# A change to a kernel

A Trainium2 kernel in raw Bass. Each change is traced through the code before it is run; then its result is given, and at the end why.

## The inputs

From the reference program:

~~~python
D_MODEL = 2048
BATCH = 1
SEQ = 256
DEPTH = 1
MIX_WIDTH = D_MODEL
ATTN_WIDTH = MIX_WIDTH // 2
CONV_WIDTH = MIX_WIDTH - ATTN_WIDTH
N_HEADS = 8
HEAD_DIM = ATTN_WIDTH // N_HEADS
QK_DIM = HEAD_DIM // 2
CONV_K = 3
D_FF = ((8 * D_MODEL + 3 * 256 - 1) // (3 * 256)) * 256
N_BUCKETS = 32
MAX_DISTANCE = 128
Q_BLOCK = 128
NORM_EPS = 1e-6
SUBLN_EPS = 1e-5
IN_COLS = 3 * ATTN_WIDTH + 3 * CONV_WIDTH
N_META = 16
HEAD_DIM_2 = 64
RWKV_HEADS = 16
RWKV_WIDTH = RWKV_HEADS * HEAD_DIM_2
FOX_HEADS = 16
FOX_WIDTH = FOX_HEADS * HEAD_DIM_2
DECAY_LORA = 96
AAA_LORA = 96
GATE_LORA = 256
D_FF_2 = -(-8 * D_MODEL // (3 * 256)) * 256
RMS_EPS = 1e-6
GN_EPS = 64e-5
ATTN_SCALE = HEAD_DIM_2 ** -0.5
RWKV_SPLITS = (RWKV_WIDTH, 2 * RWKV_WIDTH, 3 * RWKV_WIDTH,
               3 * RWKV_WIDTH + DECAY_LORA, 3 * RWKV_WIDTH + DECAY_LORA + AAA_LORA)
RWKV_COLS = 3 * RWKV_WIDTH + DECAY_LORA + AAA_LORA + GATE_LORA
FOX_SPLITS = (FOX_WIDTH, 2 * FOX_WIDTH, 3 * FOX_WIDTH)
def setup_inputs(seed=0):
    out = dict(first_inputs(seed))
    for name, value in second_inputs(seed + 1).items():
        if name != "x":
            out[name + "_2"] = value
    return out
def setup_inputs(seed=0):
    import zlib
    import numpy as np
    out = dict(_drawn_inputs(seed))
    spreads = {}
    factors = {'lambda_q1': 3.548,
     'lambda_q2': 56.63,
     'norm1_g_2': 2.999,
     'rwkv_w2_2': 8.0,
     'rwkv_a0_2': 7.363,
     'rwkv_k_k_2': 64.0,
     'rwkv_k_a_2': 5.288,
     'rwkv_gn_w_2': 30.381,
     'rwkv_gn_b_2': 64.0,
     'fox_q_norm_g_2': 8.0,
     'fox_k_norm_g_2': 8.0,
     'norm2_g_2': 8.0}
    for name, (base, spread) in spreads.items():
        noise = np.random.default_rng([zlib.crc32(name.encode()), seed]).standard_normal(out[name].shape)
        drawn = base * np.exp(spread * noise) if base else spread * noise
        out[name] = __import__('jax').numpy.asarray(drawn.astype(out[name].dtype))
    for name, factor in factors.items():
        out[name] = (out[name] * factor).astype(out[name].dtype)
    return out
~~~

## The kernel

This version passes the check below. Parts that the changes do not touch are left out, as marked.

~~~python
import itertools
import math
from contextlib import ExitStack
import numpy as np
import concourse.bass as bass
from concourse import mybir
P = 128
D = 2048
SEQ = 256
META = 16
TOK = META + SEQ
KT = D // P
# ... lines 13 to 29 left out
SIDE_BANK = 6
# ... lines 31 to 33 left out
MASKED = -1e30
# ... lines 35 to 43 left out
def constants():
    p = np.arange(P)
    parts = {}
# ... lines 47 to 84 left out
    parts["line_mask"] = np.tile(np.where(dist >= 0, 0.0, MASKED), (P, 1))
# ... lines 86 to 96 left out
    def did(self, step):
        self.next += 1
        assert self.steps[step] == self.next, (step, self.steps[step], self.next)
        return self.sem, 1
    def after(self, step):
        return self.sem, self.steps[step]
class Linear:
    def __init__(self, iters, units, first_unit, first_tile, tiles_per_iter):
        self.iters, self.units = iters, units
        self.u0, self.t0, self.tiles = first_unit, first_tile, tiles_per_iter
# ... lines 107 to 111 left out
def transformer_pair_kernel(nc, a, out, table_at):
    ctx = ExitStack()
    with ctx:
        sb = lambda name, shape, dt=F32: ctx.enter_context(nc.sbuf_tensor(name, shape, dt))
        sem = lambda name: ctx.enter_context(nc.semaphore(name))
# ... lines 117 to 126 left out
        rstd = sb("rstd", [P, TOK])
        inv = sb("inv", [P, TOK])
# ... lines 129 to 138 left out
        psum = ctx.enter_context(nc.psum_tensor("psum", [P, 8, 512], F32))
# ... lines 140 to 156 left out
        X = slice(META, TOK)
        def cols(w, kt0, col, step, width=UNIT_C):
            v = w.rearrange("(k p) n -> p k n", p=P)
            def src(i):
                c = bass.ds(col + step * i, width) if step else slice(col, col + width)
# ... lines 162 to 166 left out
        def rows(w, col):
            v = w.rearrange("(i k p) n -> p i k n", p=P, k=UNIT_K)
            def src(i):
                return v[:, bass.ds(i, 1), :, col:col + UNIT_C].rearrange("p i k n -> p (i k) n")
# ... lines 171 to 178 left out
        plan = [
            ("w_in", 6, [cols(w_in, k, 0, UNIT_C) for k in full], 4),
            ("conv", 24, tiles_of(w_in, CONV_BLOCKS), 1),
# ... lines 182 to 185 left out
            ("rkv", 6, [cols(w_in2, k, 0, UNIT_C) for k in full], 4),
            ("lora", 1, [cols(w_in2, k, 3072, 0, 448) for k in full], 4),
            ("fox", 24, tiles_of(w_in2, [FOX0 + P * n for n in range(24)]), 1),
            ("gates", 32, tiles_of(w_in2, [GATE0 + P * n for n in range(32)]), 1),
# ... lines 190 to 194 left out
        L, u, t, d, n_side = {}, 0, 0, 0, 0
# ... lines 196 to 207 left out
        L["rkv"].unrolled = 6
        L["lora"].extra = [cols(w_in2, k, GATE0 - LANES, 0, 64) for k in full]
        L["lora"].width = UNIT_C
# ... lines 211 to 216 left out
        acc_free = sem("acc_free")
# ... lines 218 to 227 left out
        def wait(eng, s, value):
            if not isinstance(value, int) or value > 0:
                eng.wait_ge(s, value)
        def stream_sp(lin):
            n = len(lin.units)
            def body(i):
                for s, src in enumerate(lin.units):
                    u = lin.u0 + n * i + s
# ... lines 236 to 247 left out
        def unit_hi(lin, i, s, halves=range(2)):
            n, wd = len(lin.units), lin.width
            u = lin.u0 + n * i + s
            nc.scalar.wait_ge(raw_ready[s % RAW], 16 * (lin.u0 // RAW + (n // RAW) * i + s // RAW + 1))
# ... lines 252 to 258 left out
        def unit_lo(lin, i, s, halves=range(2)):
            n, wd = len(lin.units), lin.width
            u = lin.u0 + n * i + s
# ... lines 262 to 267 left out
        def products(dst, w1, w0, k, tok, first, last, wide=False):
            pe, n = nc.tensor, tok.stop - tok.start
            if wide:
                both_parts = act[:, :, k, tok]
                pe.matmul(dst.rearrange("p (h n) -> p h n", h=2), w1, both_parts, start=first, stop=False,
# ... lines 273 to 275 left out
            pe.matmul(dst, w1, act_hi[:, k, tok], start=first, stop=False, skip_group_check=True)
            pe.matmul(dst, w1, act_lo[:, k, tok], start=False, stop=False, skip_group_check=True)
            return pe.matmul(dst, w0, act_hi[:, k, tok], start=False, stop=last, skip_group_check=True)
        def unit_mm(lin, i, s, tiles, k0, tok, start, stop, first_of_bank=None, back=3, bank_wait={},
                    by_k=None, mid={}):
            pe = nc.tensor
            u = lin.u0 + len(lin.units) * i + s
            def begin(m, place):
                if start and place is not None and place >= 0:
                    wait(pe, acc_free, lin.t0 + lin.tiles * i + place - back)
                    if m in bank_wait:
                        pe.wait_ge(*bank_wait[m])
            if by_k is not None:
                for k in range(UNIT_K):
# ... lines 290 to 292 left out
                    for m, (dst, c, wd, place) in enumerate(tiles):
# ... lines 294 to 296 left out
                        mm = products(dst, w1, w0, k0 + k, tok, start and k == 0,
                                      stop and k == UNIT_K - 1, lin in wide)
# ... lines 299 to 305 left out
            for m, (dst, c, wd, place) in enumerate(tiles):
# ... lines 307 to 309 left out
                for k in range(UNIT_K):
                    w1, w0 = w_hi[:, s % 2, k, c:c + wd], w_lo[:, s % 2, k, c:c + wd]
                    first = start and k == 0 and (first_of_bank is None or first_of_bank[m])
                    mm = products(dst, w1, w0, k0 + k, tok, first, stop and k == UNIT_K - 1, lin in wide)
# ... lines 314 to 317 left out
        def wait_tile(lin, i, g, m):
            if m == 3:
                size = len(lin.units) * 4 // max(lin.tiles, 4)
                nc.vector.wait_ge(unit_used, lin.u0 + len(lin.units) * i + size * (g + 1))
# ... lines 322 to 326 left out
        def run_hooks(hooks, i, s):
            if isinstance(i, int):
                for f in list(hooks.get((i, s), ())) + list(hooks.get(s, ()) if i == 0 else ()):
                    f()
        def stream_act(lin, hooks={}, after_unit={}, made=0):
            def body(i):
                for s in range(len(lin.units)):
                    run_hooks(hooks, i, s)
                    if not isinstance(i, int) or i > 0 or s >= made:
# ... lines 336 to 340 left out
        def stream_dve(lin, evac, hooks={}, made=0, ahead=None, apart=()):
            n, groups = len(lin.units), lin.tiles // 4
            size = n // groups
            def body(i):
                for s in range(n):
                    run_hooks(hooks, i, s)
                    if not isinstance(i, int) or (i > 0 or s >= made) and (i, s) not in apart:
                        unit_lo(lin, i, s)
                    if s % size == 0:
# ... lines 350 to 352 left out
                        elif not isinstance(i, int) or i > 0:
                            evac(i - 1, groups - 1)
                run_hooks(hooks, i, n)
            repeat(nc.vector, lin.iters, body, lin.unrolled)
            if ahead:
                ahead()
            evac(lin.iters - 1, groups - 1)
        def stream_pe(lin, tok, hooks={}, widths=(P,) * 4, ks=None, made=0, bank_wait={}, by_k=None,
# ... lines 361 to 368 stand in the diff
                        continue
                    g, k = divmod(s, size)
                    c = np.cumsum((0,) + widths)
                    bank = first_bank(lin, i, g)
                    tiles = [(psum[0:widths[m], bank + m, 0:ntok], int(c[m]), widths[m], 4 * g + m)
                             for m in range(4)]
                    if lin.extra:
                        tiles = [(psum[0:96, 4, 0:ntok], UNIT_C - 96, 96, -1)] + tiles
                    k0 = ks[s] if ks else UNIT_K * k
                    apart = lin in by_turns or bank and lin is L["w_in"]
                    unit_mm(lin, i, s, tiles, k0, tok, k == 0, k == size - 1, back=7 if apart else 3,
                            mid=mid.get((i, s) if isinstance(i, int) else None, {}),
                            bank_wait=bank_wait.get((i, s) if isinstance(i, int) else None, {}),
                            by_k=by_k if isinstance(i, int) and i == 0 and g == 0 else None)
# ... lines 383 to 388 stand in the diff
                return 4
            if lin not in by_turns:
                return 0
            return 4 * (1 - (g if lin.tiles == 8 else i % 2))
# ... lines 393 to 397 left out
        def side_sp(*lins):
            for lin in lins:
                for u in range(lin.u0, lin.u1):
                    nc.sync.wait_ge(lo_ready, 2 * (u - RAW + 1))
                    nc.sync.dma_start(side_view(w_raw, u % RAW, 0, KT), lin.units[0](u - lin.u0)) \
                        .then_inc(raw_ready[u % RAW], 16)
        def side_count(lin, u):
            return lin.s0 + u - lin.u0
# ... lines 406 to 409 left out
        def side_hi(first, lin, u, n):
            if n == 0:
                nc.scalar.wait_ge(raw_ready[u % RAW], 16 * (u // RAW + 1))
            if n == 3 or u < first + 2:
# ... lines 414 to 423 left out
        def side_mm(lin, u, q, tok):
            pe, t = nc.tensor, u - lin.u0
            if q == 0:
                pe.wait_ge(acc_free, lin.t0 + t - 1)
            if q % 2 == 0:
                pe.wait_ge(*quarter_ready(side_lo_ready, lo_ready, lin, u, q // 2))
            hi, lo = side_view(w_hi, u % 2, 0, KT), side_view(w_lo, u % 2, 0, KT)
            dst = psum[:, SIDE_BANK + t % 2, 0:tok.stop - tok.start]
            for k in (2 * q, 2 * q + 1):
                pe.matmul(dst, hi[:, k], act_hi[:, k, tok], start=k == 0, stop=False,
                          skip_group_check=True)
                pe.matmul(dst, hi[:, k], act_lo[:, k, tok], start=False, stop=False,
                          skip_group_check=True)
                mm = pe.matmul(dst, lo[:, k], act_hi[:, k, tok], start=False, stop=k == KT - 1,
                               skip_group_check=True)
            if q == 7:
                mm.then_inc(unit_used, 1)
# ... lines 441 to 450 stand in the diff
            u, q = (u + 1, 3) if q == 0 else (u + 2, q - 1)
            return units[u] + (q,) if u < len(units) else None
        def side_units(lins):
            return [(lin, u) for lin in lins for u in range(lin.u0, lin.u1)]
        def side_act(*lins):
            units = side_units(lins)
            for n in range(7):
                side_hi(lins[0].u0, *units[n // 4], n % 4)
                if n == 3:
                    yield
            for n in range(4 * len(units)):
                nxt = side_next(units, n)
                if nxt:
                    side_hi(lins[0].u0, *nxt)
                yield
                yield
        def side_dve(*parts):
            units = side_units([lin for lin, evac in parts])
            evacs = {lin.u0: evac for lin, evac in parts}
# ... lines 470 to 473 left out
            for n in range(4 * len(units)):
                lin, u = units[n // 4]
                if n % 4 == 0 and n:
                    nc.vector.wait_ge(unit_used, u)
                    lin, u = units[n // 4 - 1]
                    evacs[lin.u0](u - lin.u0)
# ... lines 480 to 486 left out
            evacs[lin.u0](u - lin.u0)
        def beside(side):
            def go(n=None):
                while n != 0 and next(side, "end") != "end":
                    n = n and n - 1
            return go
        def ready_beside(side):
            next(side)
            return beside(side)
# ... lines 496 to 502 left out
        def down_act(lin, act_base):
            def body(i, slot):
                if isinstance(i, int) and i == 0:
                    nc.scalar.wait_ge(unit_used, lin.u0 - 3)
                    nc.scalar.wait_ge(hid_done, hid_ready(lin)[1] - L["ffn"].iters + 1)
                else:
                    nc.scalar.wait_ge(unit_used, lin.u0 + 4 * (i - 1))
                    nc.scalar.wait_ge(*hid_ready(lin))
                nc.scalar.activation(act_hi[:, 4 * slot:4 * slot + 4, X], hid[:, bass.ds(4 * i, 4), :],
# ... lines 512 to 515 left out
        def down_lo(lin, act_base, i, slot):
            nc.vector.wait_ge(act_hi_ready, act_base + i + 1)
            nc.vector.tensor_tensor(act_lo[:, 4 * slot:4 * slot + 4, X],
                                    hid[:, bass.ds(4 * i, 4), :],
# ... lines 520 to 524 left out
        def down_dve(lin, act_base, last=lambda s: None):
            def body(i, slot):
                if not isinstance(i, int) or i > 0:
                    down_lo(lin, act_base, i, slot)
                for s in range(1, 4):
                    unit_lo(lin, i, s)
                    if isinstance(i, int) and i == lin.iters - 1:
# ... lines 532 to 535 left out
        def down_pe(lin, lo_base, before_last=lambda s: None):
            def body(i, slot):
                nc.tensor.wait_ge(act_lo_ready, lo_base + i + 1)
                first = isinstance(i, int) and i == 0
                last = isinstance(i, int) and i == lin.iters - 1
                for s in range(4):
                    if first and s < 2:
                        nc.tensor.wait_ge(acc_free, lin.t0 - 2 + 2 * s)
# ... lines 544 to 546 left out
                    unit_mm(lin, i, s, tiles, 4 * slot, X, first, last, [True, False] * 2)
# ... lines 548 to 554 left out
        def hid_ready(lin):
            return hid_done, (L["ffn"].iters if lin is L["down"] else 2 * L["ffn"].iters)
        def take_tiles(lin, i, g, dst, op1=None):
            for m in range(4):
                wait_tile(lin, i, g, m)
                nc.vector.tensor_tensor(dst(m), psum[:, first_bank(lin, i, g) + m, 0:SEQ], rstd[:, X],
                                        ALU.mult).then_inc(acc_free, 1)
        scaled = sem("scaled")
        def add_halves(lin, i, g, dst):
            for m in range(4):
                wait_tile(lin, i, g, m)
                nc.vector.tensor_reduce(dst(m), psum[:, first_bank(lin, i, g) + m]
                                        .rearrange("p (h n) -> p n h", h=2), AX, ALU.add) \
                    .then_inc(acc_free, 1)
        def ffn_evac(lin, q):
            n = lin.iters * q
            by_token = rstd[:, X].unsqueeze(1).broadcast_to([P, 4, SEQ])
            def evac(i, g):
                part = up_n if g else gate_n
                add_halves(lin, i, g, lambda m: part[:, m])
                nc.vector.wait_ge(acc_free, lin.t0 + 8 * i + 4 * g + 4)
                nc.vector.tensor_tensor(part, part, by_token, ALU.mult) \
                    .then_inc(scaled, 1)
                if g == 1:
                    nc.vector.wait_ge(silu_done, n + i + 1)
                    nc.vector.wait_ge(scaled, 2 * (n + i + 1))
                    nc.vector.tensor_tensor(hid[:, bass.ds(4 * i, 4), :], gate_s, up_n, ALU.mult) \
# ... lines 582 to 592 left out
        sum_sq = sb("sum_sq", [P, TOK])
        def norm_inv(name, tok, bank=4):
            n = tok.stop - tok.start
            def f():
                nc.vector.wait_ge(mean_done, NORM[name] + 1)
                nc.vector.tensor_scalar(inv[:, tok], psum[:, bank, 0:n], 1.0 / D, RMS_EPS,
                                        ALU.mult, ALU.add).then_inc(var_done, 1)
                nc.vector.wait_ge(var_done, NORM[name] + 1)
                nc.vector.reciprocal(inv[:, tok], inv[:, tok]).then_inc(inv_done, 1)
            return f
        def norm_rstd(name, tok):
            def f():
                nc.scalar.wait_ge(inv_done, NORM[name] + 1)
                nc.scalar.activation(rstd[:, tok], inv[:, tok], ACT.Sqrt).then_inc(rstd_done, 1)
            return f
        ACT_BASE, LO_BASE, at, at_lo = {}, {}, 0, 0
        for n in ("w_in", "w_out", "ffn", "down", "rkv", "branch", "w_o", "ffn2", "down2"):
# ... lines 610 to 613 left out
        def parts_free(name, k):
            if name in PREV:
                nc.scalar.wait_ge(unit_used, L[PREV[name]].u1 - 3 + k // 4)
            elif name == "rkv":
                nc.scalar.wait_ge(unit_used, L["down"].u1)
            elif name == "branch":
                last = side_count(L["gates"], L["gates"].u1 - 1)
                if k < 12:
                    nc.scalar.wait_ge(side_used, 3 * last + k // 4 + 1)
                else:
                    nc.scalar.wait_ge(unit_used, L["gates"].u1)
        def part_hi(name, src, k, tok, gain=None):
            if k % 4 == 0:
                parts_free(name, k)
            nc.scalar.activation(act_hi[:, k, tok], src, ACT.Copy,
                                 scale=1.0 if gain is None else gain).then_inc(act_hi_ready, 1)
        def part_lo(name, src, k, tok, gain=None):
            nc.vector.wait_ge(act_hi_ready, ACT_BASE[name] + k + 1)
            hi = act_hi[:, k, tok].bitcast(F32)
            if gain is None:
# ... lines 634 to 659 left out
        class GroupNorm:
            def __init__(self, nth, tok, squares=None, parts=None, bank=4):
                self.nth, self.tok, self.bank = nth, tok, bank
                self.squares, self.parts = (SQ, n_part) if squares is None else (squares, parts)
# ... lines 664 to 666 left out
            def group_part(self, g):
# ... lines 668 to 672 left out
                v.tensor_tensor(self.parts[:, g, 0:n], one[:, 0], one[:, 1], ALU.add).then_inc(group_sum, 1)
            def group_mean(self):
                n = self.tok.stop - self.tok.start
                for g in range(4):
                    nc.tensor.wait_ge(group_sum, 4 * self.nth + g + 1)
                    mm = nc.tensor.matmul(psum[:, self.bank, 0:n], ones[:, :], self.parts[:, g, 0:n],
                                          start=g == 0, stop=g == 3)
                mm.then_inc(mean_done, 1)
        class Post(GroupNorm):
# ... lines 682 to 685 left out
            def square(self, g):
                nc.scalar.wait_ge(acc_free, self.t0 + 4 * g + 4)
# ... lines 688 to 693 left out
            def square_last(self):
                for k in range(12, KT):
                    nc.scalar.wait_ge(acc_free, self.t0 + k + 1)
# ... lines 697 to 718 left out
            def rstd(self):
                nc.vector.wait_ge(post_std, self.q + 1)
                nc.vector.reciprocal(rstd[:, X], inv[:, X]).then_inc(post_rstd, 1)
# ... lines 722 to 772 left out
        def copy_tiles(lin, i, g, dst):
            for m in range(4):
                wait_tile(lin, i, g, m)
                nc.vector.tensor_copy(dst(m), psum[:, m, 0:SEQ]).then_inc(acc_free, 1)
# ... lines 777 to 803 left out
        def start_sp():
            sp = nc.sync
            sp.dma_start(meta_in[0:META], a["meta_tokens_2"]).then_inc(s_meta, 16)
# ... lines 807 to 887 left out
        def start_pe_lines(n):
            pe = nc.tensor
            if n == 0:
                pe.wait_ge(s_line, 32)
                pe.wait_ge(acc_free, L["w_in"].t0 + 8)
# ... lines 893 to 993 left out
        def mixer_pe(side):
# ... lines 995 to 997 left out
            pe.wait_ge(acc_free, L["w_in"].t1)
# ... lines 999 to 1063 left out
        def mixer_act(side):
# ... lines 1065 to 1124 left out
            s.activation(rstd[:, X], inv[:, X], ACT.Sqrt).then_inc(*at_act.did("crstd"))
# ... lines 1126 to 1130 left out
        def mixer_dve(side):
# ... lines 1132 to 1183 left out
            def conv(*tiles):
                for j in tiles:
                    v.wait_ge(*at_act.after(("y", j)))
                    for tap in (1, 2):
                        if tap == 2:
                            v.wait_ge(*at_dve.after(("conv1", j)))
                        v.scalar_tensor_tensor(out=gc_t[:, j, tap:SEQ], in0=hc_t[:, j, 0:SEQ - tap],
                                               scalar=va(W_CONV + CT * (2 - tap) + j),
                                               in1=gc_t[:, j, tap:SEQ], op0=ALU.mult, op1=ALU.add) \
                            .then_inc(*at_dve.did((f"conv{tap}", j)))
            def by_gate(n):
                c = slice(2 * n, 2 * n + 2)
                v.wait_ge(acc_free, L["conv"].t0 + 16 + 2 * n + 2)
# ... lines 1197 to 1199 left out
            conv(0, 1, 2)
# ... lines 1201 to 1206 left out
            conv(3)
# ... lines 1208 to 1216 left out
            conv(4, 5)
            side(4)
            conv(6, 7)
# ... lines 1220 to 1238 left out
            v.tensor_scalar(inv[:, X], psum[:, 5, 0:SEQ], 1.0 / 1024, RMS_EPS, ALU.mult, ALU.add) \
                .then_inc(*at_dve.did("cvar"))
            v.wait_ge(*at_dve.after("cvar"))
            v.reciprocal(inv[:, X], inv[:, X]).then_inc(*at_dve.did("cinv"))
            v.wait_ge(*at_act.after("crstd"))
            for j0 in (0, 4):
                for j in range(j0, j0 + 6):
                    if j < j0 + 4:
                        v.scalar_tensor_tensor(out=hc_t[:, j], in0=gb_t[:, j], scalar=va(G_CONV + j),
                                               in1=rstd[:, X], op0=ALU.mult, op1=ALU.mult) \
# ... lines 1249 to 1253 left out
        def conv_evac(t):
# ... lines 1255 to 1257 left out
            nc.vector.tensor_tensor(dst, psum[:, SIDE_BANK + t % 2, 0:SEQ], rstd[:, X], ALU.mult) \
                .then_inc(acc_free, 1)
            if CT <= t < 2 * CT:
                nc.vector.wait_ge(acc_free, L["conv"].t0 + t + 1)
# ... lines 1262 to 1266 left out
        def mixer_pool():
# ... lines 1268 to 1272 left out
            for h in range(H):
# ... lines 1274 to 1276 left out
                src = bass.AP(tensor=line.tensor, offset=line.offset + P - 1,
                              ap=[[SEQ + P - 1, P], [1, SEQ]])
                g.dma_start(bias[:, h % 2], src).then_inc(bias_loaded[h % 2], 16)
        def stream_sp_first(lin):
            with nc.sync.Fori(1, lin.iters) as i:
                for n, src in enumerate(lin.units):
                    wait(nc.sync, lo_ready, 2 * (lin.u0 + len(lin.units) * i + n - RAW + 1))
                    nc.sync.dma_start(w_raw[:, n % RAW, :, :], src(i)).then_inc(raw_ready[n % RAW], 16)
        def down_sp(lin):
            def body(i):
                for s, src in enumerate(lin.units):
                    w = src(i)
                    nc.sync.wait_ge(lo_ready, 2 * (lin.u0 + 4 * i + s - RAW + 1))
# ... lines 1290 to 1292 left out
        def down_copy(lin, s):
            for m in range(4 * s, 4 * s + 4):
# ... lines 1295 to 1298 left out
                nc.vector.tensor_copy(f_out[:, m], down_out(m)).then_inc(acc_free, 1)
        ALL = slice(0, TOK)
        PIECES = [slice(0, META), slice(META, META + P), slice(META + P, TOK)]
        BLOCK2_IN = ("rkv", lambda k: vb(G_N1 + k), ALL)
        def take(lin, i, g, dst, tok, widths=(P,) * 4):
            n = tok.stop - tok.start
            for m in range(4):
                wait_tile(lin, i, g, m)
                w = widths[m]
                nc.vector.tensor_tensor(dst(m)[0:w], psum[0:w, first_bank(lin, i, g) + m, 0:n],
                                        rstd[0:w, tok], ALU.mult) \
                    .then_inc(acc_free, 1)
        ZP = TOK + 1
        z = area(0, 28, ZP)
        at0 = 28 * ZP
# ... lines 1314 to 1319 left out
        mh = [slice(32 * h, 32 * h + META) for h in range(2)]
# ... lines 1321 to 1341 left out
        def zt(n):
            return z[:, n, 1:ZP]
# ... lines 1344 to 1346 left out
        rw_dve_steps = ["zero", "om"] + [("z", n) for n in range(24)] + ["ones_row"]
# ... lines 1348 to 1359 left out
        for j in range(8):
            rw_dve_steps += [(n, j) for n in ["ld", "a", "t1", "kf", "kkn", "rk", "b", "bh", "kh", "ah", "rh",
                                              "bv"] + INV_DVE
                             + ["x0", "u0", "s0", "sh1", "x1", "u1", "sd", "s1", "sh2", "x2", "u2",
# ... lines 1364 to 1379 left out
        for j in range(8):
            rw_pe_steps += [(n, j) for n in ["sums", "bonus", "toks", "gram"] + PE_INV
                            + ["x0", "u0", "s0", "x1", "u1", "y1s1", "x2", "u2", "y2"]]
            rw_pe_steps += [(n, j + 1) for n in ("logits", "kkspread") if j < 7] + [("yc", j)]
        rw_pe_steps += ["ysum"] + [("out", j) for j in range(8)]
        rd, ra, rp = (Order(sem(n), s) for n, s in (("rwkv_dve", rw_dve_steps), ("rwkv_act", rw_act_steps),
                                                    ("rwkv_pe", rw_pe_steps)))
        fox_dram = nc.dram_tensor("fox_rows", [24, P, TOK], F32, kind="Internal").ap()
# ... lines 1388 to 1401 stand in the diff
            def slices(j):
                b, c = j % 2, slice(j * P, (j + 1) * P)
                if j >= 2:
                    g.wait_ge(*rp.after(("logits", j - 2)))
# ... lines 1406 to 1408 left out
            def gate_slices(j):
                b, c = j % 2, slice(j * P, (j + 1) * P)
# ... lines 1411 to 1421 left out
            for t in range(24):
# ... lines 1423 to 1425 left out
                g.wait_ge(acc_free, L["fox"].t0 + t + 1)
                g.dma_start(fox_dram[t], fox_stage[t % 4]).then_inc(spilled[t % 4], 16)
# ... lines 1428 to 1443 left out
        def rwkv_pe(side):
# ... lines 1445 to 1454 left out
            def front(j):
# ... lines 1456 to 1465 left out
                pe.matmul(psum[:, 1, 0:TOK], a2s[0:LORA, b], z[0:LORA, 25, 1:ZP], start=True, stop=True) \
# ... lines 1467 to 1476 left out
            for j in range(8):
# ... lines 1478 to 1495 left out
                hs = [slice(h * RHD, (h + 1) * RHD) for h in range(2)]
                for n, src in enumerate((bh[:, 0:META], kh[:, 0:META], zt(16 + j)[:, 0:META])):
# ... lines 1498 to 1504 left out
                for c in range(2):
                    t0, t1 = META + c * P, META + c * P + 64
# ... lines 1507 to 1515 left out
                for n, src in enumerate((kh, bh)):
                    for h, r in enumerate(hs):
                        mm = pe.matmul(psum[mh[h], 4, n * META:(n + 1) * META], src[r, 0:META],
                                       ar[r, 0, 0:META], start=True, stop=True)
# ... lines 1520 to 1578 left out
                pe.matmul(psum[:, 1, 0:RHD], inv_m_all[:, 0:2].rearrange("p n t -> p (n t)"), xs[:, 0],
                          start=True, stop=True) \
                    .then_inc(*rp.did(("u0", j)))
                side(1)
                pe.wait_ge(*rd.after(("u0", j)))
# ... lines 1584 to 1658 left out
        def shifted(n):
            rows = rows_of(n)
            nc.scalar.wait_ge(acc_free, L["rkv"].t0 + n + 1)
            if n == 0:
                nc.scalar.wait_ge(*rd.after("zero"))
# ... lines 1664 to 1668 left out
        def lerp(n):
            v, rows = nc.vector, rows_of(n)
            v.wait_ge(*ra.after(("zm", n)))
            v.scalar_tensor_tensor(out=z[0:rows, n, 1:ZP], in0=z[0:rows, n, 1:ZP],
                                   scalar=om[0:rows, n:n + 1], in1=shifts[n % 3][0:rows],
# ... lines 1674 to 1680 stand in the diff
        def lerps(f, i, s):
            some = lambda ns: [lambda n=n: f(n) for n in ns]
            t = 4 * (i - 1)
            at = lambda s: s if i == 6 else (i, s)
# ... lines 1685 to 1690 left out
        def rwkv_act(side):
# ... lines 1692 to 1708 left out
            s.activation(tw[0:LORA, :], z[0:LORA, 24, 1:ZP], ACT.Tanh).then_inc(*ra.did("tanh"))
            s.activation(sg, z[:, 26:28, 1 + META:ZP], ACT.Sigmoid).then_inc(*ra.did("sigm"))
# ... lines 1711 to 1715 left out
            for j in range(8):
                PEA = lambda n: rp.after((n, j))
                s.wait_ge(*PEA("logits"))
                s.activation(ld[0:META, 0], psum[0:META, 0, 0:P], ACT.Tanh, scale=0.5)
# ... lines 1720 to 1728 left out
                s.activation(to_mid, psum[:, 3, META:META + P + 1:P], ACT.Exp, scale=-1.0)
                s.activation(from_mid, psum[:, 4, META - 1:META + P:P], ACT.Exp) \
# ... lines 1731 to 1773 left out
            s.activation(y_sq, z[:, 0:8, 1 + META:ZP], ACT.Square).then_inc(*ra.did("ysq"))
# ... lines 1775 to 1781 left out
            side(16)
            s.wait_ge(*rd.after("yinv"))
            s.activation(rows_kk[:, 0:SEQ], rows_kk[:, 0:SEQ], ACT.Sqrt).then_inc(*ra.did("yr"))
            side(16)
# ... lines 1786 to 1791 stand in the diff
            v.tensor_scalar(half_a0[:, :], vec[:, 1, V_A0:V_A0 + 8], 0.5, None, ALU.mult)
            for n in range(24, 28):
                lerp(n)
            v.memset(gm, 0.0).then_inc(*rd.did("gm_zero"))
# ... lines 1796 to 1802 left out
            for j in range(8):
# ... lines 1804 to 1807 left out
                v.tensor_scalar(ld[0:META, 0], ld[0:META, 0], 0.5, 0.5, ALU.mult, ALU.add)
# ... lines 1809 to 1845 left out
                def both_sizes(h, meta=True):
                    hc = slice(2 * h, 2 * h + 2)
# ... lines 1848 to 1861 left out
                for h in heads:
                    gram_mask(0, h).then_inc(*D_(("gram", h)))
                    if h:
                        for n in heads:
                            ins = v.tensor_tensor(gm0[mh[n], :, mh[n]],
                                                  psum[mh[n], 4, 0:2 * META].rearrange("p (n t) -> p n t", n=2),
                                                  mask[mh[n], mh[n]].unsqueeze(1).broadcast_to([META, 2, META]),
# ... lines 1869 to 1916 left out
                v.wait_ge(*PEA("u0"))
                v.tensor_copy(us[0:PAIR, 0], psum[0:PAIR, 1, 0:RHD]) \
                    .then_inc(*D_("u0"))
# ... lines 1920 to 1955 left out
                v.tensor_copy(zt(j)[:, META:TOK], psum[:, 3, 0:SEQ]).then_inc(*D_("yc"))
# ... lines 1957 to 1966 left out
            for j in range(8):
                yj = zt(j)[:, META:TOK]
# ... lines 1969 to 1972 left out
                v.scalar_tensor_tensor(out=yj, in0=yj, scalar=vb(V_GNB + j), in1=zt(16 + j)[:, META:TOK],
# ... lines 1974 to 1980 left out
        V_ROWS = 16 * ZP
        fsq = [area(28 * ZP, 8, TOK), area(V_ROWS, 8, TOK)]
        at0 = V_ROWS
        fs_s = [place(2, META + P + TOK) for _ in range(2)]
        fwm = place(2, SEQ)
        assert at0 <= 24 * ZP
# ... lines 1987 to 1995 left out
        qn = [inv[:, 0:SEQ], tab[:, table_at["head_sum"][0]:table_at["head_center"][1]]]
        kn = [scan_tab[:, 768:768 + TOK], sum_sq]
        c_rows = sem("c_rows")
        vt = lam_in[:, :, :].rearrange("p a b -> p (a b)").rearrange("p (a b) -> p a b", a=2)
        N1, N2 = META + P, TOK
        fr = slice(32, 32 + LANES)
# ... lines 2002 to 2016 left out
        qk_rows = (slice(0, LANES), slice(32, 32 + LANES))
        def fox_dve_f():
            v = nc.vector
            v.tensor_tensor(flk[fr], psum[fr, 4, 0:TOK], rstd[fr, :], ALU.mult).then_inc(*fd.did("f1"))
# ... lines 2021 to 2035 left out
        def fox_dve(side):
# ... lines 2037 to 2040 left out
            v.tensor_copy(lft[0:META, 0:1], psum[0:META, 1, 0:LANES].unsqueeze(1))
# ... lines 2042 to 2196 left out
        def fox_pe(side):
# ... lines 2198 to 2218 left out
            for j in range(8):
                for n, rows in enumerate((slice(0, 32), qk_rows[1])):
# ... lines 2221 to 2227 left out
            def values(j):
# ... lines 2229 to 2232 left out
                pe.transpose(psum[0:META, 2, 2 * P:3 * P], fv[:, j, PIECES[0]], ident) \
                    .then_inc(*fp.did(("v", j)))
            for j in range(9):
# ... lines 2236 to 2260 left out
                for h in range(2):
                    w1, w2 = fs[:, h, 0:N1], fs[:, h, N1:]
                    pe.transpose(psum[:, h, 0:P], w1[:, META:N1], ident)
                    pe.transpose(psum[:, h, P:2 * P], w2[:, META:N1], ident)
                    pe.transpose(psum[:, h, 2 * P:3 * P], w2[:, N1:TOK], ident)
                    pe.transpose(psum[0:META, 3, 2 * h * P:(2 * h + 1) * P], w1[:, 0:META], ident)
                    mm = pe.transpose(psum[0:META, 3, (2 * h + 1) * P:(2 * h + 2) * P], w2[:, 0:META],
# ... lines 2268 to 2276 left out
                hs = [slice(h * RHD, (h + 1) * RHD) for h in range(2)]
                for h, r in enumerate(hs):
                    pe.matmul(psum[r, 2, 0:SEQ], vtm[0:META, r], fwm[0:META, h], start=True, stop=False,
# ... lines 2280 to 2299 left out
        gate_parts = [z[:, 8:16, 0:SEQ], area(after_gm, 6, SEQ), area(24 * ZP, 4, SEQ),
                      area(28 * ZP, 14, SEQ)]
# ... lines 2302 to 2304 left out
        assert len(gate_tiles) == 32 and 28 * ZP + 14 * SEQ <= after_gm
# ... lines 2306 to 2308 left out
        def y_src(k):
            return zt(k)[:, META:TOK] if k < 8 else fq[:, k - 8, X]
        def gates_evac(t):
# ... lines 2312 to 2319 left out
            v.tensor_tensor(gate_tiles[t], psum[:, SIDE_BANK + t % 2:SIDE_BANK + t % 2 + 1, 0:SEQ],
                            rstd[:, X].unsqueeze(1), ALU.mult).then_inc(acc_free, 1)
        def gates_sigmoid(n):
            nc.scalar.wait_ge(acc_free, L["gates"].t0 + 18 if n < 2 else L["gates"].t1)
# ... lines 2324 to 2327 left out
        def branch_evac(i, g):
            lin, v = L["branch"], nc.vector
            if isinstance(i, int) and i == 0:
                v.wait_ge(gates_done, g + 1)
            for m in range(4):
# ... lines 2333 to 2336 left out
                v.tensor_tensor(dst, psum[:, b:b + 1, 0:SEQ], gate_tiles[KT * g + 4 * i + m], ALU.mult) \
                    .then_inc(acc_free, 1)
            if g == 1:
                v.wait_ge(acc_free, lin.t0 + 8 * i + 8)
                part = merged[:, 4 * i:4 * i + 4]
                v.tensor_tensor(part, part, gated, ALU.add).then_inc(merged_done, 1)
        def add_evac(i, g):
            lin, v = L["w_o"], nc.vector
            for m in range(4):
                wait_tile(lin, i, g, m)
                t, b = res[:, bass.ds(4 * i + m, 1), X], first_bank(lin, i, g) + m
                v.tensor_tensor(t, psum[:, b:b + 1, 0:SEQ], t, ALU.add).then_inc(acc_free, 1)
        y_out = area(0, 2, D)
        end_pe, end_cp, stored = sem("end_pe"), [sem("end_act"), sem("end_dve")], sem("stored")
        def down2_add(g):
            lin = L["down2"]
            for m in range(4 * g, 4 * g + 4):
# ... lines 2354 to 2357 left out
                nc.vector.tensor_tensor(res[:, m, X], down_out(m), res[:, m, X], ALU.add) \
                    .then_inc(acc_free, 1)
        def end_transpose(g):
            nc.tensor.wait_ge(acc_free, L["down2"].t1 - KT + 4 * g + 4)
            for b in range(2):
                for j in range(4):
                    mm = nc.tensor.transpose(psum[:, 2 * g + b, j * P:(j + 1) * P],
                                             res[:, 4 * g + j, META + b * P:META + (b + 1) * P], ident)
# ... lines 2366 to 2374 left out
        def end_sp():
            for g in range(4):
                c = slice(512 * g, 512 * g + 512)
# ... lines 2378 to 2385 left out
        def last_square(g):
            nc.scalar.wait_ge(acc_free, L["w_o"].t0 + 4 * g + 4)
# ... lines 2388 to 2392 left out
        def _(sp):
# ... lines 2394 to 2396 left out
            side_sp(L["conv"])
# ... lines 2398 to 2400 left out
            stream_sp(L["rkv"])
            stream_sp(L["lora"])
            side_sp(L["fox"], L["gates"])
# ... lines 2404 to 2409 left out
        def _(pe):
            start_pe_x(0)
            start_pe_x(1)
            stream_pe(L["w_in"], X, both(
                {1: [lambda: start_pe_x(2)], 2: [lambda: start_pe_x(3)]},
                {4: [pre.group_mean, start_pe_vec1]},
# ... lines 2416 to 2422 stand in the diff
                      ks=W_OUT_K, mid={(0, 0): {2: mixer_conv_sum}})
            p.mean_last()
            stream_pe(L["ffn"], X, {4: [p.group_mean]}, by_k=LO_BASE["ffn"],
                      bank_wait={(0, 4): p.bank_wait()})
            p = posts[1]
            down_pe(L["down"], LO_BASE["down"], lambda s: s > 2 and p.mean_part(0))
            p.mean_part(1)
            p.mean_last()
            stream_pe(L["rkv"], ALL, {4: [p.group_mean]}, by_k=LO_BASE["rkv"],
# ... lines 2432 to 2438 stand in the diff
            stream_pe(L["w_o"], X, parts_wait("w_o"))
            stream_pe(L["ffn2"], X, both(parts_wait("ffn2"), {4: [last_norm.group_mean]}),
                      bank_wait={(0, 4): {LAST_MEAN: (var_done, NORM["n2"] + 1)}})
            down_pe(L["down2"], LO_BASE["down2"], lambda s: s > 1 and end_transpose(s - 2))
# ... lines 2443 to 2445 left out
        def _(act):
# ... lines 2447 to 2454 left out
            mixer_act(ready_beside(side_act(L["conv"])))
# ... lines 2456 to 2467 left out
            unit_hi(L["rkv"], 0, 0)
# ... lines 2469 to 2472 left out
            stream_act(L["rkv"], both(p.act_hooks((1, 2)), all_lerps(shifted, 2)), made=2)
            stream_act(L["lora"], lerps(shifted, 6, 2))
            side = ready_beside(side_act(L["fox"], L["gates"]))
# ... lines 2476 to 2487 left out
            for k in range(KT):
                if k == 8:
                    unit_hi(L["ffn2"], 0, 1)
                if k % 4 == 0:
                    act.wait_ge(acc_free, L["w_o"].t0 + k + 4)
# ... lines 2493 to 2500 left out
        def _(v):
# ... lines 2502 to 2504 left out
            def to_proj(i, g):
                if isinstance(i, int) and i == 0:
# ... lines 2507 to 2510 left out
                take_tiles(lin, i, g, lambda m: proj[:, bass.ds(4 * i + m, 1), :])
            stream_dve(lin, to_proj, both(
# ... lines 2513 to 2516 left out
                {at: [lambda n=n: start_dve_lines(n)] for n, at in enumerate(((2, 2), (2, 3), (2, 4), (3, 1)))}),
                       made=1, apart=[(1, 1)],
                       ahead=lambda: sides.append(ready_beside(side_dve((L["conv"], conv_evac)))))
# ... lines 2520 to 2526 left out
            def ffn_take(i, g):
                if isinstance(i, int) and i == 0 and g == 0:
# ... lines 2529 to 2541 left out
            unit_lo(L["rkv"], 0, 0)
            down_copy(L["down"], 3)
            def to_z(first, widths=(P,) * 4):
                def evac(i, g):
# ... lines 2546 to 2553 stand in the diff
            stream_dve(L["lora"], to_z(24, lora_w), lerps(lerp, 6, 3), made=1,
                       ahead=lambda: sides.append(ready_beside(side_dve((L["fox"], fox_evac),
                                                                        (L["gates"], gates_evac)))))
            fox_dve_f()
# ... lines 2558 to 2580 left out
            def ffn2_take(i, g):
                if isinstance(i, int) and i == 0 and g == 0:
# ... lines 2583 to 2628 left out
~~~

## The check

Each version is built for the chip and then run in the instruction-level simulator with its race detector on. The run must end, and the outputs must be finite and agree with the reference within bounds. A version can fail by a data race, a semaphore race, a deadlock, NaN or inf, wrong values, a read of memory that it has not written, or a refusal by the build. The simulator fills memory that was never written with NaN and refuses most reads of bytes that still belong to an earlier tile. The race detector takes semaphore waits and drains, with what follows from them, as order. Queue order serves between TensorE's matmuls and transposes, except in the row-tile case below; on another engine it does not order a compute instruction's write after an earlier compute instruction's read, whatever the distance. It also counts as data races, when nothing orders them, two engines on one PSUM bank and 32-partition quadrant, reads included; two matmuls from different row tiles of one tiling mode into one bank and quadrant; and two Pool instructions in which different Q7 cores both read or both write the same 16 partitions, the cores being counted from each operand's start partition. A wait on an engine's compute instruction covers its earlier compute instructions. Most reads of SBUF or PSUM bytes last written under another tensor's name are refused, padding included.

## Change 1, to the kernel above

~~~diff
--- before.py
+++ after.py
@@ -361,8 +361,10 @@
                       mid={}):
             n, groups = len(lin.units), lin.tiles // 4
             size = n // groups
-            ntok = 512 if lin in wide else tok.stop - tok.start
+            all_tok = tok
             def body(i):
+                tok = R_TOK if r_tiles(lin, i) else all_tok
+                ntok = 512 if lin in wide else tok.stop - tok.start
                 for s in range(n):
                     run_hooks(hooks, i, s)
                     if isinstance(i, int) and i == 0 and s < made:
@@ -383,6 +385,9 @@
                 run_hooks(hooks, i, n)
             repeat(nc.tensor, lin.iters, body, lin.unrolled)
         wide = [L[n] for n in ("ffn", "ffn2")]
+        R_TOK = slice(META - 2, TOK)
+        def r_tiles(lin, i):
+            return lin is L["rkv"] and isinstance(i, int) and i < 2
         by_turns = [L[n] for n in ("ffn", "rkv", "branch", "w_o", "ffn2")]
         def first_bank(lin, i, g):
             if lin is L["w_in"] and isinstance(i, int) and i == 1:
@@ -441,10 +446,10 @@
             elif q % 2:
                 mm.then_inc(side_used, 1)
         def side_pe(*parts):
-            for lin, tok in parts:
+            for lin, tok_of in parts:
                 for u in range(lin.u0, lin.u1):
                     for q in range(8):
-                        side_mm(lin, u, q, tok)
+                        side_mm(lin, u, q, tok_of(u - lin.u0))
                         yield
         def side_next(units, n):
             u, q = divmod(n, 4)
@@ -1388,14 +1393,17 @@
         spilled = [sem(f"spilled{n}") for n in range(4)]
         fox_loaded = sem("fox_loaded")
         fox_stage = [sum_sq[:, :], inv[:, :], z[:, 26, 1:ZP], z[:, 27, 1:ZP]]
+        def fox_tok(t):
+            return X if t < 8 else ALL
         def fox_evac(t):
             v = nc.vector
             if t in (2, 3):
                 v.wait_ge(*ra.after("sigm"))
             if t >= 4:
                 v.wait_ge(spilled[t % 4], 16 * (t // 4))
-            v.tensor_tensor(fox_stage[t % 4], psum[:, SIDE_BANK + t % 2, 0:TOK], rstd[:, :], ALU.mult) \
-                .then_inc(acc_free, 1)
+            tok = fox_tok(t)
+            v.tensor_tensor(fox_stage[t % 4][:, tok], psum[:, SIDE_BANK + t % 2, 0:tok.stop - tok.start],
+                            rstd[:, tok], ALU.mult).then_inc(acc_free, 1)
         def rwkv_pool():
             g = nc.gpsimd
             w2, a2, g2, w0 = a["rwkv_w2_2"][0], a["rwkv_a2_2"][0], a["rwkv_g2_2"][0], a["rwkv_w0_2"]
@@ -1674,7 +1682,8 @@
                                    op0=ALU.mult, op1=ALU.add).then_inc(*rd.did(("z", n)))
         def lerp_ready():
             v = nc.vector
-            v.memset(z[:, :, 0:1], 0.0).then_inc(*rd.did("zero"))
+            v.memset(z[:, 0:8, 0:1 + R_TOK.start], 0.0)
+            v.memset(z[:, 8:28, 0:1], 0.0).then_inc(*rd.did("zero"))
             v.tensor_scalar(om, vec[:, 1, MU_RKV:MU_RKV + 28], -1.0, 1.0, ALU.mult, ALU.add) \
                 .then_inc(*rd.did("om"))
             v.wait_ge(*rd.after("om"))
@@ -1786,6 +1795,8 @@
         def rwkv_dve(side):
             v = nc.vector
             v.memset(tw[LORA:LORA + 1, :], 1.0).then_inc(*rd.did("ones_row"))
+            v.memset(sum_sq[:, 0:META], 0.0)
+            v.memset(inv[:, 0:META], 0.0)
             v.memset(gm0, 0.0)
             v.memset(tokm, 0.0)
             v.memset(inv_m_all, 0.0)
@@ -2416,7 +2427,7 @@
                 {(2, n + 1): [lambda n=n: start_pe_lines(n)] for n in range(4)}),
                 bank_wait={(1, 0): {2: start_dve.after("vec1"), 3: (var_done, NORM["pre"] + 1)}},
                 by_k=LO_BASE["w_in"])
-            mixer_pe(beside(side_pe((L["conv"], X))))
+            mixer_pe(beside(side_pe((L["conv"], lambda t: X))))
             p = posts[0]
             stream_pe(L["w_out"], X, both(parts_wait("w_out"),
                                           {(g + 1, 3): [lambda g=g: p.mean_part(g)] for g in range(2)}),
@@ -2432,7 +2443,7 @@
                       bank_wait={(1, 0): p.bank_wait()})
             pe.wait_ge(acc_free, L["rkv"].t1 - 4)
             stream_pe(L["lora"], ALL, widths=lora_w)
-            side = beside(side_pe((L["fox"], ALL), (L["gates"], X)))
+            side = beside(side_pe((L["fox"], fox_tok), (L["gates"], lambda t: X)))
             rwkv_pe(side)
             fox_pe(side)
             stream_pe(L["branch"], X, parts_wait("branch"), ks=[0, 4, 8, 12], made=2)
@@ -2546,8 +2557,9 @@
                     if first == 0 and isinstance(i, int) and i == 0:
                         unit_lo(L["rkv"], 1, 1)
                         posts[1].norm_inv()
-                    take(L["lora" if first else "rkv"], i, g,
-                         lambda m: z[:, bass.ds(first + 4 * i + m, 1), 1:ZP], ALL, widths)
+                    lin = L["lora" if first else "rkv"]
+                    tok = R_TOK if r_tiles(lin, i) else ALL
+                    take(lin, i, g, lambda m: z[:, bass.ds(first + 4 * i + m, 1), 1 + tok.start:ZP], tok, widths)
                 return evac
             stream_dve(L["rkv"], to_z(0), both(p.dve_hooks(), {(1, 0): [lerp_ready]}, all_lerps(lerp, 3)), made=1, apart=[(1, 1)],
                        ahead=lambda: unit_lo(L["lora"], 0, 0))
~~~

### Trace

1. The diff, hunk by hunk.
- `stream_pe`: `tok` and `ntok` are now chosen inside `body(i)`. This touches the PSUM column counts and the `act_hi`/`act_lo` token slices.
- New `R_TOK = slice(META - 2, TOK)` = 14..271, and `r_tiles`, true for rkv with integer i < 2.
- `side_pe`: takes a function of t in place of a slice. Banks 6 and 7.
- `fox_tok`, `fox_evac`: t < 8 uses X, 256 columns of `sum_sq`, `inv`, z[26] and z[27].
- `lerp_ready`: the zero memset becomes z[:, 0:8, 0:15] plus z[:, 8:28, 0:1].
- `rwkv_dve`: two new memsets, `sum_sq[:, 0:META]` and `inv[:, 0:META]`.
- Callers of `side_pe`: lambdas for conv and gates, `fox_tok` for fox.
- `to_z`: tok and the z destination follow `r_tiles`.

2. Names and scope. `body` assigns `tok` locally, and the outer value is kept as `all_tok`. `unit_mm(..., tok, ...)` and `0:ntok` sit in the same body. For ffn, `lin in wide` still gives 512, with tok = X in `products`. For rolled loops `isinstance(i, int)` is false, so `all_tok` is used. `R_TOK`, `r_tiles` and `fox_tok` are defined in the kernel function before any engine body is traced. Closed.

3. Do PE and DVE pick the same iterations? `L["rkv"].unrolled = 6` with 6 iterations makes every i a Python integer, and rkv has 24 tiles, 4 per iteration. On PE, i = 0 and 1 use 258 columns (272 − 14), and i = 2..5 use 272. On DVE, `evac(i - 1, groups - 1)` inside body and `evac(lin.iters - 1, ...)` after it pass integers 0..5, and `to_z` applies the same predicate. The lora call has `first` = 24, so `lin` is lora and `r_tiles` is false. The tiles are psum[.., 0:258] × rstd[14:272] → z[.., 15:273], all 258 wide. A bank holds 512 fp32. Start 14 and count 258 are both even. Closed.

4. PSUM accumulation with the smaller width. The first matmul has `start and k == 0`, and the Trainium skill page on PSUM says `first_mm` clears the bits over the whole 2 KiB bank on the written quadrants. The later 272-column groups begin with the same flag, so columns 258..271 are overwritten, not accumulated onto stale data. In the side banks, t = 8 (272 columns) follows t = 6 (256 columns) in bank 6, and its k = 0 has `start=k == 0`. Nobody reads past 256 or 258 in the short tiles, because the evacuations use the same count. Closed.

5. Values of the r tiles. Column 1 + t of z holds token t. The memset writes columns 0..14 (pad and tokens 0..13), and `take` writes 15..272 (tokens 14..271). No gap, no overlap. `lerp` mixes token t with t − 1. Token 16 needs token 15, which is computed, so X is correct. Token 14 mixes with the zero of token 13, and tokens 0..13 stay zero, so these meta r values are wrong but finite. Who uses r there? The output side reads `zt(j)[:, META:TOK]`, `psum[:, 3, 0:SEQ]` and z[:, 0:8, 1+META:ZP]. The meta gram uses `src` from kh and bh against `ar[r, 0, 0:META]`. If index 0 is the a half, r does not enter; index 0 is not printed as such. In the RWKV recurrence r reads the state and does not update it, so meta r matters only for meta outputs, and every printed output read starts at META. The only divisions and logarithms apply to other quantities as far as printed. Closed on the printed lines.

6. Order of the enlarged memset against readers. `{(1, 0): [lerp_ready]}` runs in `run_hooks(hooks, i, s)` before `evac(0, 0)`. `shifted(0)` on ACT waits `rd.after("zero")`. That increment is on the second memset, and the wait covers the first one as an earlier Vector instruction. `shifted(n)` for n = 1..7 waits `acc_free` t0 + n + 1, raised by later Vector instructions. `lerp(n)` waits `ra.after(("zm", n))`, which follows. The step counter is advanced once, so `Order` matches. Closed.

7. Order of the enlarged memset against earlier users of the area under z. The earlier version wrote column 0 of all 28 tiles at this same point. The new bytes are columns 1..14 of tiles 0..7, at offsets 273n + 1..273n + 14. If a 256-stride tensor lay there from offset 0, tile 7 would end at 1911 + 14 = 1925 < 2048, the same 256-block that column 0 (1911) hits. So each row block newly written was already written at the same time. The layout of those earlier tensors is left out. The parts feeding rkv come from that data, and the first evacuation follows directly. No printed reader is exposed.

8. Fox staging buffers. For t < 8 only columns 16..271 are written, but `g.dma_start(fox_dram[t], fox_stage[t % 4])` reads all 272. Are 0..15 defined? Slots 0 and 1 have the new memsets at the head of `rwkv_dve`. Every `fox_evac` comes from `side(...)`, and the generator's earlier `next(side)` stops at its first yield, before t = 0 is evacuated, since `evacs` is reached only for n ≥ 4. Slots 2 and 3 are z[26] and z[27], whose columns 1..16 hold the lora result and then `lerp(26)` and `lerp(27)`: finite, written under the same z. Pool waits `acc_free >= L["fox"].t0 + t + 1`, and that increment is on a Vector instruction later than the memsets and lerps, so they are covered. `sigm` reads 1 + META onward, and the wait for t in (2, 3) remains. Closed.

9. Overwrites in the slots. t = 4..7 wait `spilled[t % 4] >= 16`, and t = 8 (ALL) waits 32, so column 0..15 writes at t = 8..11 follow two completed spills. Each slot has its own semaphore. Closed.

10. The new memsets against earlier reads of `inv` and `sum_sq`. ACT's `norm_rstd` reads `inv[:, tok]` and then produces rstd; Vector's `take` consumes rstd in rkv and lora, long before `rwkv_dve`. A Vector read in the reciprocal goes through `inv_done` to ACT and back through the rstd wait, so the write after read has an order by semaphores, not just by queue. No printed line reads `sum_sq` before these memsets. The move forward relative to `fox_evac(0)` loses the wait on fox unit 0, which does not read `sum_sq`. No fault is shown.

11. Fox meta q values. Tiles 0..7 are q by `FOX_SPLITS`. Meta columns are 0 or finite lerp values, and RMS normalisation adds an epsilon. The printed attention reads are `fwm[0:META, h]` over SEQ queries with `w1[:, META:N1]` and `w2[:, ...]` as key slices, and the output is `fq[:, k - 8, X]`. K and V (t ≥ 8) keep ALL. Meta queries reach no output. Closed.

12. Weighing. No fault is met. The riskiest access is the spill DMA of full stage rows for t < 8, closed by the memsets of `sum_sq` and `inv` before the first `side` step and Pool's `acc_free` wait. The second is token 15 for the shift, closed by `R_TOK` starting at 14. Remaining doubt lies in the area layout and meta r. The forecast is a pass.

Verdict before the run: it passes the check (chance of passing: 84 in 100).

### Result

The version passed the check. It also gave the right result on a Trainium2 chip.

## Why change 1 passed

A near version read memory that it had not written, or went out of bounds:

~~~text
RuntimeError: Attempt to read data for sbuf tensor sum_sq (id: 24) accessed memory that's partially uninitialized
~~~

From that version to this one:

~~~diff
--- before.py
+++ after.py
@@ -1796,4 +1796,6 @@
             v = nc.vector
             v.memset(tw[LORA:LORA + 1, :], 1.0).then_inc(*rd.did("ones_row"))
+            v.memset(sum_sq[:, 0:META], 0.0)
+            v.memset(inv[:, 0:META], 0.0)
             v.memset(gm0, 0.0)
             v.memset(tokm, 0.0)
~~~

The easiest place to break is the spill of the fox tiles. For t < 8, `fox_tok` returns `X`, so `fox_evac` writes only columns 16 to 271 of `fox_stage[t % 4]`. `g.dma_start(fox_dram[t], fox_stage[t % 4])` still reads all 272.

Slot 0 is `sum_sq[:, :]`, and `v.memset(sum_sq[:, 0:META], 0.0)` supplies the missing 16 columns. The near version lacks that memset and the one for `inv`, and its message names `sum_sq` as "partially uninitialized". It does not name the reader; the spill of t = 0 is the likely one. It also does not show whether `inv` needed its memset, since the run stopped at `sum_sq`. Slots 2 and 3 are z[26] and z[27], whose meta columns the lora tiles and `lerp` fill.

The order holds because Pool waits `acc_free` at `L["fox"].t0 + t + 1`. A Vector compute instruction issued after the memsets raises that count, and a wait on an engine's compute instruction covers its earlier compute instructions. The deciding rule, that memory must be written before it is read, comes from the check and the message.

The zeros are harmless in value: they stand for meta queries, while the printed output read is `fq[:, k - 8, X]`. Token 15, needed by the shift of token 16, stays computed because `R_TOK` starts at `META - 2`.

The trace in hindsight. Step 8 decided it: it asked who writes columns 0 to 15 of each staging slot and closed slots 0 and 1 with the two new memsets, which is where the near version fails. 

Several steps rested on left-out lines: step 5 on which half of `ar` index 0 holds, step 7 on the earlier layout under z, step 8 on where `side_dve` yields, and step 11 on the fox normalisation. The passing run settles that these raise no fault in the check, and the chip run gave the right result. Whether the `inv` memset is needed alone is not run.

To carry over. When a producer is narrowed to fewer columns while a DMA still moves the whole staging buffer, check for every rotating slot who writes the dropped columns under that tensor's name, and which wait orders that write before the DMA.
